# A change to a kernel

A Trainium2 kernel in raw Bass. Each change is traced through the code before it is run; then its result is given, and at the end why.

## The inputs

From the reference program:

~~~python
D_MODEL = 1024
BATCH = 1
SEQ = 512
DEPTH = 1
MEM_LEN = 256
ATT_HEADS = 16
ATT_KV_HEADS = 4
ATT_HEAD_DIM = 64
WINDOW = 128
HG_HEADS = 8
HG_DK = 128
HG_DV = D_MODEL // HG_HEADS
HG_CHUNK = 64
X_HEADS = 4
X_HEAD_DIM = D_MODEL // X_HEADS
N_GROUPS = 4
EXPERTS_PER_GROUP = 8
N_EXPERTS = N_GROUPS * EXPERTS_PER_GROUP
TOP_K = 2
EXPERT_FF = 512
EPS = 1e-6
NEG_BIG = -1e30
F_FLOOR = 1e-30
ATT_Q = ATT_HEADS * ATT_HEAD_DIM
ATT_KV = ATT_KV_HEADS * ATT_HEAD_DIM
HG_K = HG_HEADS * HG_DK
HG_V = HG_HEADS * HG_DV
IN_WIDTHS = (ATT_Q, ATT_KV, ATT_KV, HG_K, HG_K, HG_V, HG_V, D_MODEL, D_MODEL)
P_IN = ATT_Q + 2 * ATT_KV + 2 * HG_K + 2 * HG_V + 2 * D_MODEL
kernel_name = "hybrid_swa_sink_hgrn2_gated_merge_hier_moe"
_drawn_inputs = setup_inputs
def setup_inputs(seed: int = 0) -> dict:
    key = jax.random.key(seed)
    ks = jax.random.split(key, 20)
    n = jax.random.normal
    D = D_MODEL
    return {
        "x": n(ks[0], (BATCH, SEQ, D), jnp.float32),
        "mem": n(ks[1], (BATCH, MEM_LEN, D), jnp.float32),
        "mix_norm": 1.0 + 0.05 * n(ks[2], (DEPTH, D), jnp.float32),
        "w_in": n(ks[3], (DEPTH, D, P_IN), jnp.float32) * D ** -0.5,
        "b_in": 0.02 * n(ks[4], (DEPTH, P_IN), jnp.float32),
        "attn_sinks": 0.5 * n(ks[5], (DEPTH, ATT_HEADS), jnp.float32),
        "hg_lb_logits": 0.5 * n(ks[6], (DEPTH, HG_K), jnp.float32),
        "hg_out_norm": 1.0 + 0.05 * n(ks[7], (DEPTH, HG_DV), jnp.float32),
        "w_out": n(ks[8], (DEPTH, D, D), jnp.float32) * D ** -0.5,
        "cross_norm": 1.0 + 0.05 * n(ks[9], (DEPTH, D), jnp.float32),
        "mem_norm": 1.0 + 0.05 * n(ks[10], (D,), jnp.float32),
        "w_cq": n(ks[11], (DEPTH, D, D), jnp.float32) * D ** -0.5,
        "w_ckv": n(ks[12], (DEPTH, D, 2 * D), jnp.float32) * D ** -0.5,
        "w_co": n(ks[13], (DEPTH, D, D), jnp.float32) * D ** -0.5,
        "ffn_norm": 1.0 + 0.05 * n(ks[14], (DEPTH, D), jnp.float32),
        "w_router": n(ks[15], (DEPTH, D, N_GROUPS + N_EXPERTS), jnp.float32) * D ** -0.5,
        "b_router": 0.01 * n(ks[16], (DEPTH, N_GROUPS + N_EXPERTS), jnp.float32),
        "w_gate_up": n(ks[17], (DEPTH, N_EXPERTS, D, 2 * EXPERT_FF), jnp.float32) * D ** -0.5,
        "w_down": n(ks[18], (DEPTH, N_EXPERTS, EXPERT_FF, D), jnp.float32) * EXPERT_FF ** -0.5,
        "final_norm": 1.0 + 0.05 * n(ks[19], (D,), jnp.float32),
    }
def setup_inputs(seed=0):
    import zlib
    import numpy as np
    out = dict(_drawn_inputs(seed))
    spreads = {}
    factors = {'attn_sinks': 8.0,
     'cross_norm': 3.005,
     'mem_norm': 2.872,
     'ffn_norm': 2.717,
     'b_router': 6.891}
    for name, (base, spread) in spreads.items():
        noise = np.random.default_rng([zlib.crc32(name.encode()), seed]).standard_normal(out[name].shape)
        drawn = base * np.exp(spread * noise) if base else spread * noise
        out[name] = __import__('jax').numpy.asarray(drawn.astype(out[name].dtype))
    for name, factor in factors.items():
        out[name] = (out[name] * factor).astype(out[name].dtype)
    return out
~~~

## The kernel

This version passes the check below. Parts that the changes do not touch are left out, as marked.

~~~python
import numpy as np
import concourse.bass as bass
from concourse import mybir
from concourse.alu_op_type import AluOpType as ALU
from contextlib import ExitStack
F32 = mybir.dt.float32
I32 = mybir.dt.int32
U32 = mybir.dt.uint32
ACT = mybir.ActivationFunctionType
AX = mybir.AxisListType
P = 128
SEQ, D, MEM = 512, 1024, 256
NT, MT, KC = SEQ // P, MEM // P, D // P
HEADS, KVH, HD = 16, 4, 64
# ... lines 15 to 19 left out
ATT_SCALE, X_SCALE = HD ** -0.5, XD ** -0.5
# ... lines 21 to 26 left out
class Steps:
    def __init__(self, eng, sem, turn=0, per=0):
        self.eng, self.sem, self.base, self.per, self.n = eng, sem, turn * per, per, 0
    def did(self, ins):
        self.n += 1
        ins.then_inc(self.sem, 1)
    def sync(self):
        self.eng.wait_ge(self.sem, self.base + self.n)
    def link(self, ins):
        self.did(ins)
        self.sync()
    def close(self):
        assert self.n == self.per, f"{self.n} steps in a turn, not {self.per}"
class Order:
    def __init__(self, eng):
        self.eng, self.last = eng, None
    def ended(self, sem, value):
        self.last = (sem, value)
# ... lines 45 to 48 left out
def build_kernel(nc, x, mem, mix_norm, w_in, b_in, attn_sinks, hg_lb_logits, hg_out_norm, w_out, cross_norm,
                 mem_norm, w_cq, w_ckv, w_co, ffn_norm, w_router, b_router, w_gate_up, w_down, final_norm, out):
    with ExitStack() as whole:
        def sb(name, shape, dt=F32, ctx=whole):
            return ctx.enter_context(nc.sbuf_tensor(name, shape, dt))
        psum = [whole.enter_context(nc.psum_tensor(f"bank{i}", [P, 512], F32)) for i in range(8)]
        ident = sb("ident", [P, P])
# ... lines 56 to 63 left out
        bias_in, g_mix, g_mem, g_cross, g_ffn, lb_in, gn_hg = (
            cols[:, a:b] for a, b in ((0, 60), (60, 68), (68, 76), (76, 84), (84, 92), (92, 100), (100, 101)))
        x_rows = sb("x_rows", [P, NT, D])
# ... lines 67 to 78 left out
        weights_landed = {n: [whole.enter_context(nc.semaphore(f"{n}_landed{i}")) for i in range(WB)]
# ... lines 80 to 87 left out
        mem_t = sb("mem_t", [P, KC, MEM], ctx=front_scope)
# ... lines 89 to 113 left out
def setup_phase(nc, psum, v):
    g = v
    with ExitStack() as ctx:
        def sb(name, shape, dt=F32):
            return ctx.enter_context(nc.sbuf_tensor(name, shape, dt))
        def sem(name):
            return ctx.enter_context(nc.semaphore(name))
        x_t = sb("x_first", [P, KC, SEQ])
        k_mem, mem_t, h_mix, ring = g["k_mem"], g["mem_t"], g["h_mix"], g["ring"]
        x_rows = g["x_rows"]
        mem_rows = sb("mem_rows", [P, MT, D])
        squares = sb("squares", [P, D])
        diag = sb("diag", [P, NT, P])
        rstd = sb("rstd", [P, SEQ])
        ss, ln, r, a = (sb(n, [P, MT + NT]) for n in ("ss_0", "ln_0", "r_0", "a_0"))
# ... lines 129 to 133 left out
        g_mix, g_mem, lb_in = g["g_mix"], g["g_mem"], g["lb_in"]
# ... lines 135 to 137 left out
        tr_x, tr_mem, x_got, mem_got = sem("tr_x"), sem("tr_mem"), sem("x_got"), sem("mem_got")
        squared, rooted, spread, spread_mm = sem("squared"), sem("rooted"), sem("diag_set"), sem("rstd_spread")
        lb_exp, steps, h_done = sem("lb_exp"), sem("setup_steps"), sem("h_mix_set")
        mm_done, evac = sem("block_mm"), sem("block_read")
        ident, ones = g["ident"], g["ones"]
        mem_cols, x_cols = slice(0, MT), slice(MT, MT + NT)
        block = ctx.enter_context(nc.Block())
# ... lines 145 to 148 left out
                     row(92, 100, g["hg_lb_logits"][0]), row(100, 101, g["hg_out_norm"][0])]
        wide_loads = [(sinks[:], g["attn_sinks"][0].partition_broadcast(P)),
                      (v_bias[:], g["b_in"][0, C_VA:C_QH].partition_broadcast(P)),
# ... lines 152 to 157 stand in the diff
                src = columns(g["w_ckv"], n) if n < KC else columns(g["w_in"], n - KC, C_KA)
                if n >= 4:
                    sp.wait_ge(mm_done, n - 3)
                sp.dma_start(ring[:, n % 4], src).then_inc(g["ring_landed"][n % 4], 16)
            sp.dma_start(mem_rows[:], g["mem"][0].rearrange("(n p) d -> p n d", p=P)).then_inc(mem_landed, 16)
            weights(0)
            sp.dma_start(x_rows[:], g["x"][0].rearrange("(n p) d -> p n d", p=P)).then_inc(x_landed, 16)
            for n in range(1, BLOCKS):
                weights(n)
            sp.wait_ge(x_got, KC)
            sp.dma_start(g["x_kept"], x_t[:]).then_inc(x_spilled, 16)
            for q, c in enumerate((C_FH, C_QH, C_IH, C_QA, C_OG, C_GA, C_GH)):
                sp.dma_start(g["slot_at"][q], columns(g["w_in"], 0, c)).then_inc(g["win_landed"][q], 16)
            sp.wait_ge(x_spilled, 16)
        @block.scalar
        def _(act):
# ... lines 174 to 179 left out
            def root(rows, n, cols, before):
                for t in range(n):
# ... lines 182 to 184 left out
                    act.activation(squares[:], rows[:, t], ACT.Square, scale=D ** -0.5,
                                   accum_out=ss[:, c:c + 1]).then_inc(squared, 1)
                act.wait_ge(squared, before + n)
                act.activation(ln[:, cols], ss[:, cols], ACT.Ln, bias=g["eps"][:, 0:1]).then_inc(rooted, 1)
                act.wait_ge(rooted, 1 if before == 0 else 3)
                act.activation(r[:, cols], ln[:, cols], ACT.Exp, scale=-0.5).then_inc(rooted, 1)
            act.wait_ge(mem_landed, 16)
            root(mem_rows, MT, mem_cols, 0)
            act.wait_ge(steps, 2)
# ... lines 194 to 196 left out
            for k in range(KC):
                act.wait_ge(tr_x, k + 1)
                act.activation(x_t[:, k], psum[4 + k % 2][:], ACT.Copy).then_inc(x_got, 1)
        @block.gpsimd
        def _(pool):
# ... lines 202 to 223 left out
            for l in range(LEVELS):
# ... lines 225 to 229 left out
                st.did(pool.affine_select(out=lm, in_=lm, compare_op=ALU.is_ge, fill=0.0, base=h - 1,
                                          pattern=[[2 * h, 64 // h], [0, h]], channel_multiplier=-1))
        @block.tensor
        def _(pe):
            def weights_in(n):
                pe.wait_ge(g["ring_landed"][n % 4], 16 * (n // 4 + 1))
                if n >= 4:
                    pe.wait_ge(evac, n - 3)
# ... lines 238 to 243 stand in the diff
            def spread_rstd(tiles, value):
                pe.wait_ge(spread, value)
                for t in range(tiles):
                    mm = pe.matmul(psum[6][:, t * P:(t + 1) * P], ones[:], diag[:, t], start=True, stop=True)
                mm.then_inc(spread_mm, 1)
            pe.wait_ge(const, 9)
            pe.wait_ge(mem_landed, 16)
# ... lines 251 to 262 stand in the diff
            for k in range(KC):
                if k >= 2:
                    pe.wait_ge(x_got, k - 1)
                for t in range(NT):
                    mm = pe.transpose(psum[4 + k % 2][:, t * P:(t + 1) * P], x_rows[:, t, k * P:(k + 1) * P], ident[:])
# ... lines 268 to 285 left out
        def _(dve):
# ... lines 287 to 290 left out
            def root(tiles, cols, first):
                dve.wait_ge(rooted, 2 if first == 0 else 4)
                newton(dve, st, r[:, cols], a[:, cols], ss[:, cols], g["eps"][:, 0:1])
                for t in range(tiles):
                    last = dve.tensor_scalar(diag[:, t], ident[:], r[:, first + t:first + t + 1], None, ALU.mult)
                last.then_inc(spread, 1)
            root(MT, mem_cols, 0)
            dve.wait_ge(spread_mm, 1)
            st.link(dve.tensor_scalar(rstd[:, 0:MEM], psum[6][:, 0:MEM], 1.0, None, ALU.mult))
# ... lines 300 to 306 stand in the diff
            st.link(dve.tensor_tensor(lb_e[:], lb_e[:], lb[:], ALU.mult))
            st.link(dve.tensor_tensor(lb[:], lb_e[:], lb_e[:], ALU.subtract))
            pk, b = g["pack"], g["bias_in"]
            for c, col in enumerate((C_FH, C_QH, C_OG, C_GA, C_GH)):
                st.did(dve.tensor_scalar(pk[:, :, c], b[:, col // P:col // P + NJ], -1.0, None, ALU.mult))
            for c, col in enumerate((C_QH, C_QA, C_OG)):
                st.did(dve.tensor_copy(pk[:, :, 5 + c], b[:, col // P:col // P + NJ]))
            st.did(dve.tensor_copy(pk[:, :, 8], lb[:]))
# ... lines 315 to 318 left out
            def keys_out(n):
                dve.wait_ge(mm_done, n + 1)
                dve.tensor_scalar(k_mem[:, n, :], psum[n % 4][:, 0:MEM], 1.0, None, ALU.mult).then_inc(evac, 1)
# ... lines 322 to 331 left out
            for q in range(2):
                n = KC + q
                dve.wait_ge(mm_done, n + 1)
                for u in range(2):
                    src = slice(u * HD, (u + 1) * HD)
                    for half in range(2):
                        last = dve.tensor_scalar(g["k_dup"][half * HD:(half + 1) * HD, 2 * q + u], psum[n % 4][src, :],
                                                 b[src, C_KA // P + q:C_KA // P + q + 1], None, ALU.add)
                last.then_inc(evac, 1)
# ... lines 341 to 346 left out
def mixer_phase(nc, psum, g):
    ident, eps = g["ident"], g["eps"]
    with ExitStack() as ctx:
        def sb(name, shape, dt=F32, c=ctx):
            return c.enter_context(nc.sbuf_tensor(name, shape, dt))
        mix = g["mix"]
        with ExitStack() as inner:
            def t2(name, shape=(P, SEQ)):
                return [sb(f"{name}{i}", list(shape), c=inner) for i in range(2)]
            def sem(name):
                return inner.enter_context(nc.semaphore(name))
            ring = g["slot_at"]
            now = t2("now", (P, 12))
            qh, kh, bb, qa, gg, ga = (t2(n) for n in ("qh", "kh", "bb", "qa", "gg", "ga"))
# ... lines 361 to 385 left out
            q_ready, v_ready, qa_ready, og_ready = sem("q_ready"), sem("v_ready"), sem("qa_ready"), sem("og_ready")
            e_used = sem("e_used")
# ... lines 388 to 395 left out
            sinke, mst, diag, ost, om, osqd, rst, fin = (sem("sink_exp"), sem("mixer_steps"), sem("diag_mm"),
# ... lines 397 to 400 left out
            def score_at(u, n):
                bank = (SA, SB_) if n < 2 else (AL0, AL1)
                c = 0 if n == 0 else P if n == 1 else (n - 2) * 2 * P
                return bank[u], c, (P if n == 0 else 2 * P)
            tiles = [(u, n, half) for u in range(2) for n in range(NT) for half in range(2) if n or half]
            tile_no = {t: i for i, t in enumerate(tiles)}
# ... lines 407 to 412 stand in the diff
                turn(0, 0, None, 0)
                with eng.Fori(0, 3) as i:
# ... lines 415 to 418 left out
            @block.sync
            def _(sp):
                win = g["w_in"][0].rearrange("(k p) f -> p k f", p=P)
                def freed(turn, q):
                    if q != 3:
                        sp.wait_ge(blocks, NB * turn + (4 if q == 2 else q + 1))
                with sp.Fori(1, NJ) as j:
                    for q in range(NB):
                        src = win[:, :, bass.ds(sp.snap(cols[q] + j * P), P)]
                        freed(j, q)
                        sp.dma_start(ring[q], src).then_inc(landed[q], 16)
                for q in range(4):
                    sp.dma_start(g["ring"][:, q], columns(g["w_out"], q)).then_inc(g["ring_landed"][q], 16)
                for n in range(KC):
                    if n < NB:
                        freed(NJ, n)
                    else:
                        sp.wait_ge(blocks, NB * (NJ + 1) + 1)
                    sp.dma_start(ring[n % NB], columns(g["w_ckv"], KC + n)).then_inc(landed[n % NB], 16)
            @block.gpsimd
            def _(pool):
# ... lines 440 to 445 left out
                def sub(l, m, mp):
                    if l < 0:
                        pool.wait_ge(proj_done, m + 1)
                        pool.wait_ge(fin, m + 1)
# ... lines 450 to 464 left out
            def _(pe):
                pe.sem_inc(blocks, NB)
                def turn(t, par, m, kv):
                    mp = 1 - par
                    for q in range(NB):
                        if t is not None:
# ... lines 471 to 475 left out
                            bank = psum[q % 2]
# ... lines 477 to 503 left out
                def level(l, m, mp):
# ... lines 505 to 508 left out
                    bank, c0 = (AL0, AL1)[l // 2 % 2], 256 * (l % 2)
# ... lines 510 to 514 left out
                def transposes(first, last):
                    for i in range(first, last):
                        u, n, half = tiles[i]
                        bank = (SA, SB_)[i // 4 % 2]
                        src = sc[:, u, n, P * half:P * half + P]
                        mm = pe.transpose(bank[:, i % 4 * P:(i % 4 + 1) * P], src, ident[:])
                    mm.then_inc(ptr, 1)
                def piece(q, m, mp):
                    if q == 0:
# ... lines 524 to 530 stand in the diff
                            k0 = max(n - 1, 0) * P
                            mm = pe.matmul(bank[:, c:c + w], qa[mp][rows, n * P:(n + 1) * P], kcur[mp][rows, k0:k0 + w],
                                           start=True, stop=True)
                        mm.then_inc(qk, 1)
                        for c in range(NT):
                            cs = slice(c * P, (c + 1) * P)
                            mm = pe.matmul(MX0[:, cs], kh[mp][:, cs], qh[mp][:, cs], start=True, stop=True)
                        mm.then_inc(diag, 1)
# ... lines 539 to 585 left out
            def _(act):
                act.preload_act_table_set(LN_EXP_SET)
                def turn(t, par, m, kv):
                    mp = 1 - par
                    for q in range(NB):
                        if t is not None:
                            bank = psum[q % 2]
# ... lines 593 to 596 left out
                            if q == 3:
                                act.activation(qa[par][:], bank[:], ACT.Identity, bias=now[par][:, 6:7]).then_inc(qa_ready, 1)
                            elif q != 2:
                                c = (0, 1, None, None, 2, 3, 4)[q]
                                if c >= 2 or not (isinstance(t, int) and t == 0):
# ... lines 602 to 607 stand in the diff
                                act.activation(f2[:], f2[:], ACT.Ln).then_inc(lns, 1)
                        else:
                            memory_rows(q)
                        if m is not None:
                            piece(q, m, mp)
                    if t is None:
                        memory_rows(NB)
                def memory_rows(n):
                    act.wait_ge(blocks, NB * (NJ + 1) + n + 1)
                    act.wait_ge(proj_done, NJ)
                    act.activation(g["v_mem"][:, :, n * P:(n + 1) * P],
                                   psum[n % 2][:, 0:MEM].rearrange("p (t f) -> p t f", f=P), ACT.Copy).then_inc(v_got, 1)
# ... lines 620 to 622 left out
                def piece(q, m, mp):
# ... lines 624 to 628 left out
                    if q == 1:
                        act.wait_ge(mxs, m + 1)
                        act.activation(den[:], den[:], ACT.Exp).then_inc(sinke, 1)
                        for i, (u, n) in enumerate(units):
                            w = slice(P if n == 0 else 0, 2 * P)
                            act.activation(sc[:, u, n, w], sc[:, u, n, w], ACT.Exp, bias=negm[:, u, n:n + 1],
                                           accum_out=rs[:, u, n:n + 1]).then_inc(pex, 1)
# ... lines 636 to 651 left out
                    if q == 6:
                        act.wait_ge(ost, m + 1)
                        act.activation(osq[:], MX0[:], ACT.Square).then_inc(osqd, 1)
                        act.wait_ge(om, m + 1)
                        act.activation(rln[:], SA[:], ACT.Ln, bias=eps[:, 0:1]).then_inc(osqd, 1)
# ... lines 657 to 666 stand in the diff
                    if t is not None:
                        st = Steps(dve, prj, t, PROJ)
                        if not (isinstance(t, int) and t == 0):
                            dve.wait_ge(proj_done, t)
                            dve.wait_ge(fin, t)
                        dve.tensor_scalar(now[par][:], g["pack"][:, t, :], 1.0, None, ALU.mult).then_inc(cur, 1)
                        dve.tensor_scalar(kcur[par][:], g["k_dup"][:, kv, :], 1.0, None, ALU.mult)
# ... lines 674 to 680 stand in the diff
                        if m is not None:
                            piece(q, m, mp, mst_)
                    if t is not None:
                        st.close()
                    if m is not None:
                        mst_.close()
                    order.last = None
                def proj(q, t, par, st):
                    bank = psum[q % 2]
                    order.wait()
# ... lines 691 to 698 left out
                    no = (0, 1, None, None, 2, 3, 4)[q]
                    ex = e[no % 2]
                    dve.wait_ge(exps, 5 * t + no + 1)
# ... lines 702 to 704 left out
                    else:
                        first.then_inc(e_used, 1)
                        dve.wait_ge(e_used, 5 * t + no + 1)
                    if q == 0:
                        st.link(dve.reciprocal(s[:], s[:]))
                        st.link(dve.tensor_scalar(s[:], s[:], now[par][:, 9:10], None, ALU.mult))
                        dve.scalar_tensor_tensor(kh[par][:], ex[:], BIG, s[:], ALU.min, ALU.mult).then_inc(e_used, 1)
                        st.did(dve.tensor_scalar(f1[:], s[:], now[par][:, 8:9], FLOOR, ALU.add, ALU.max))
                        st.sync()
                        st.link(dve.tensor_scalar(f2[:], f1[:], LN_CUT, 1.0 / LN_CUT, ALU.min, ALU.mult))
                        dve.tensor_scalar(f1[:], f1[:], LN_CUT, None, ALU.max).then_inc(gates, 1)
                        order.ended(gates, t + 1)
                    elif q == 1:
# ... lines 718 to 736 stand in the diff
                    order.wait()
                    h = 64 >> l
                    dve.wait_ge(exd, 9 * m + l + 3)
                    if l >= 4:
                        dve.wait_ge(lev, 7 * m + l - 3)
                    dk, dq = halves(dd[l % 4], h)
                    rk, rq = halves(rr[l % 4], h)
                    kk, qq = halves(kh[mp], h)[0], halves(qh[mp], h)[1]
# ... lines 745 to 747 left out
                def add(l, m, mst_, n):
                    order.wait()
                    dve.wait_ge(lev, 7 * m + l + n)
                    bank = (AL0, AL1)[l // 2 % 2]
# ... lines 752 to 762 left out
                def piece(q, m, mp, k):
                    order.wait()
                    if q == 0:
                        dve.wait_ge(proj_done, m + 1)
                        dve.wait_ge(qk, m + 1)
                        dve.wait_ge(diag, m + 1)
                        dve.tensor_tensor(aa[:], MX0[:].rearrange("p (c t) -> p c t", t=P),
                                          ident[:].unsqueeze(1).broadcast_to([P, NT, P]), ALU.mult).then_inc(ke_r, 1)
                        for i, (u, n) in enumerate(units):
                            bank, c, w = score_at(u, n)
# ... lines 773 to 781 left out
                    if q == 1:
# ... lines 783 to 785 left out
                        order.ended(k.sem, k.base + k.n)
                        mulq(0, m, mp)
                        order.wait()
                        dve.wait_ge(ke_r, 2 * m + 2)
                    if q == 2:
# ... lines 791 to 796 left out
                        for u in range(2):
                            last = dve.tensor_tensor(sc[:, u, 1:], sc[:, u, 1:],
                                                     den[:, u, 1:].unsqueeze(2).broadcast_to([P, 3, 2 * P]), ALU.mult)
                        last.then_inc(pn, 1)
# ... lines 801 to 806 left out
                    if q == 4:
# ... lines 808 to 810 left out
                        order.wait()
                        dve.wait_ge(st_mm, m + 1)
                        for c in range(3):
                            if c == 0:
                                last = dve.tensor_copy(state[:, 0], MX0[:, 0:P])
                            else:
                                last = dve.scalar_tensor_tensor(state[:, c], state[:, c - 1],
                                                                e_b[:, c * P + P - 1:c * P + P],
                                                                MX0[:, c * P:(c + 1) * P], ALU.mult, ALU.add)
                            last.then_inc(st_up, 1)
# ... lines 821 to 825 left out
                    if q == 6:
                        dve.wait_ge(pvd, m + 1)
                        order.wait()
                        k.did(dve.tensor_tensor(tmp_att[:], MX1[:], ga[mp][:], ALU.mult))
# ... lines 830 to 835 stand in the diff
def cross_phase(nc, psum, g):
    ident, eps, mix = g["ident"], g["eps"], g["mix"]
    R = g["routing"]
    NR = NG + NE
    with ExitStack() as ctx:
        def sb(name, shape, dt=F32):
            return ctx.enter_context(nc.sbuf_tensor(name, shape, dt))
        def sem(name):
            return ctx.enter_context(nc.semaphore(name))
        def over(tile, width):
            return tile[:].rearrange("p k f -> p (k f)").rearrange("p (k t) -> p k t", t=width)
        x_t = sb("x_t", [P, KC, SEQ])
        h_rows, k_mem, v_mem, ring, x_rows = g["h_rows"], g["k_mem"], g["v_mem"], g["ring"], g["x_rows"]
# ... lines 849 to 858 left out
        ss = sb("ss_c", [P, NT, KC])
# ... lines 860 to 870 left out
        sq_rows, root_s, scaled = sem("rows_squared"), sem("root_s"), sem("h_rows_scaled")
# ... lines 872 to 879 left out
        both = ln[:, 0:NT * NE].rearrange("p (t e) -> p t e", e=NE)
        rev = sb("rev", [P, EPG])
        ROUTE_EXP = (3, 21)
        LOGITS = (psum[2], psum[3], psum[6], psum[7])
        block = ctx.enter_context(nc.Block())
        @block.sync
        def _(sp):
            def weights(n):
                sp.wait_ge(mm_done, n - 3)
                src = columns((g["w_out"], g["w_cq"], g["w_co"])[n // KC], n % KC)
                sp.dma_start(ring[:, n % 4], src).then_inc(landed[n % 4], 16)
            for n in range(4, 2 * KC):
                weights(n)
            load_gate_up(sp, g, 0, 0)
            load_down(sp, g, 0, 0)
            for n in range(2 * KC, 2 * KC + 4):
                weights(n)
            load_chunk(sp, g, 1, 1, "down")
            load_chunk(sp, g, 1, 1, "gate_up_lo")
            sp.wait_ge(scores, XH)
            load_chunk(sp, g, 1, 1, "gate_up_hi")
            for n in range(2 * KC + 4, 3 * KC):
                weights(n)
            load_chunk(sp, g, 2, 2, "gate_up_lo")
            sp.wait_ge(mm_done, 3 * KC)
            load_chunk(sp, g, 2, 2, "gate_up_hi")
            load_chunk(sp, g, 2, 2, "down")
        @block.gpsimd
        def _(pool):
            pool.iota(rev[:], [[-1, EPG]], base=EPG, channel_multiplier=0,
                      allow_small_or_imprecise_dtypes=True).then_inc(consts, 1)
            pool.wait_ge(squared, 1)
            for k in range(1, KC):
                pool.wait_ge(squared, k + 1)
                if k > 1:
                    pool.wait_ge(sq_summed, k - 1)
                pool.tensor_tensor(sq[:, 0], sq[:, 0], sq[:, k], ALU.add).then_inc(sq_summed, 1)
        @block.tensor
        def _(pe):
# ... lines 919 to 1013 left out
            route_rows(0)
            for n in range(2, KC):
# ... lines 1016 to 1027 stand in the diff
            act.dma_start(x_t[:], g["x_kept"]).then_inc(x_back, 16)
            act.dma_start(w_r[:], g["w_router"][0].rearrange("(k p) f -> p k f", p=P)).then_inc(w_r_landed, 16)
            act.dma_start(gf_row[:], g["ffn_norm"][0].partition_broadcast(P)).then_inc(gf_landed, 16)
            for k in range(KC):
                act.wait_ge(evac, k + 1)
                act.activation(hg[:, k], x_t[:, k], ACT.Copy, scale=g["g_cross"][:, k:k + 1]).then_inc(hg_set, 1)
                act.activation(sq[:, k], x_t[:, k], ACT.Square).then_inc(squared, 1)
            act.wait_ge(mean_mm, 1)
            act.activation(ln[:], psum[6][:], ACT.Ln, bias=eps[:, 0:1]).then_inc(squared, 1)
            act.wait_ge(squared, KC + 1)
            act.activation(r[:], ln[:], ACT.Exp, scale=-0.5).then_inc(squared, 1)
            for h in range(XH):
# ... lines 1040 to 1042 left out
                for t in range(NT):
                    act.activation(sc[h % 2][:, t], psum[2 + t // 2][:, t % 2 * MEM:(t % 2 + 1) * MEM], ACT.Exp,
                                   bias=mx[:, h, t:t + 1], scale=X_SCALE,
                                   accum_out=rs[:, h, t:t + 1]).then_inc(exped, 1)
# ... lines 1047 to 1053 left out
            for n in range(KC):
# ... lines 1055 to 1058 left out
                for t in range(NT if n < KC - 1 else 2):
                    if n or t:
                        act.wait_ge(sq_rows, NT * n + t)
                    act.activation(squares, here[:, t], ACT.Square, scale=D ** -0.5,
                                   accum_out=ss[:, t, n:n + 1]).then_inc(sq_rows, 1)
            act.wait_ge(root_s, 1)
            act.activation(ln_s[:], mean_s[:], ACT.Ln, bias=eps[:, 0:1]).then_inc(root_s, 1)
            act.wait_ge(root_s, 2)
            act.activation(r_s[:], ln_s[:], ACT.Exp, scale=-0.5).then_inc(root_s, 1)
            act.wait_ge(rt, 1)
            act.wait_ge(back_got_v, KC)
            for t in range(NT):
                act.activation(h_rows[:, t], h_rows[:, t], ACT.Copy, scale=r_s[:, t:t + 1]).then_inc(scaled, 1)
# ... lines 1072 to 1076 left out
        def _(dve):
# ... lines 1078 to 1107 left out
            dve.sem_inc(rooted, 1)
# ... lines 1109 to 1129 left out
            def rows_scaled(n):
                dve.wait_ge(back_got, n + 1)
                c = slice(n * P, (n + 1) * P)
                dve.tensor_tensor(h_rows[:, :, c], x_rows[:, :, c],
                                  gf_row[:, c].unsqueeze(1).broadcast_to([P, NT, P]), ALU.mult).then_inc(back_got_v, 1)
            for n in range(KC):
                residual(2 * KC + n, n)
                if n >= 1:
                    rows_scaled(n - 1)
            dve.wait_ge(back_got, KC)
            for t in range(2, NT):
                here = x_rows[:, t, D - P:]
                st.link(dve.tensor_tensor_reduce(squares_v, here, here, 1.0 / D, 0.0, ALU.mult, ALU.add,
# ... lines 1143 to 1152 stand in the diff
                last = dve.scalar_tensor_tensor(lg[:, t], LOGITS[t][:, 0:NR], r_s[:, t:t + 1], g["router_b"][:],
                                                ALU.mult, ALU.add)
            k.link(last)
# ... lines 1156 to 1159 left out
            k.did(dve.tensor_tensor(gp[:], gl, bc(g1, NG), ALU.subtract))
# ... lines 1161 to 1188 left out
            k.did(dve.tensor_tensor(R["weight_1"][:], m1[:], g1[:], ALU.mult))
            k.link(dve.tensor_tensor(t1[:], t1[:], m1[:], ALU.mult))
            k.link(dve.tensor_tensor(R["weight_2"][:], t1[:], g1[:], ALU.mult))
# ... lines 1192 to 1208 left out
def expert_phase(nc, psum, g):
    ident, h_rows = g["ident"], g["h_rows"]
    R = g["routing"]
    y_dram = nc.dram_tensor("expert_out", (NE * SEQ, D), F32, kind="Internal").ap()
    FC = FF // P
    with ExitStack() as ctx:
        def sb(name, shape, dt=F32, c=ctx):
            return c.enter_context(nc.sbuf_tensor(name, shape, dt))
        def sem(name, c=ctx):
            return c.enter_context(nc.semaphore(name))
# ... lines 1219 to 1298 left out
            def _(sp):
                def turn(e, q, w, i, j):
                    if not (isinstance(e, int) and e >= NE - WB):
                        sp.wait_ge(gu_mm, e + 1)
                        load_gate_up(sp, g, e + WB, w)
                    if not (isinstance(e, int) and (e < 1 or e - 1 >= NE - WB)):
                        sp.wait_ge(dn_mm, e)
                        load_down(sp, g, e - 1 + WB, (w - 1) % WB)
                over_experts(sp, turn)
# ... lines 1308 to 1411 left out
            def _(pool):
                pool.iota(e_base[:], [[SLOTS, NE]], base=0, channel_multiplier=0,
                          allow_small_or_imprecise_dtypes=True).then_inc(e_base_set, 1)
# ... lines 1415 to 1442 left out
def overflow_pass(nc, psum, g, v):
    R = g["routing"]
# ... lines 1445 to 1452 left out
    with ExitStack() as ctx:
        picked, gathered, xr_got, turned, got, gu_mm, ex, hid, dn_mm, y_got = (v[n] for n in (
            "picked", "gathered", "xr_got", "turned", "gath_got", "gu_mm", "ex", "hid", "dn_mm", "y_got"))
        stored, landed = v["stored"][0], {n: w[0] for n, w in g["weights_landed"].items()}
# ... lines 1457 to 1459 left out
        block = ctx.enter_context(nc.Block())
# ... lines 1461 to 1468 left out
        def _(sp):
            def turn(p, e, n):
                sp.wait_ge(stored, 32 * (n + HALF))
                load_gate_up(sp, g, e, 0)
                load_down(sp, g, e, 0)
            turns(sp, turn)
        @block.tensor
        def _(pe):
            def turn(p, e, n):
                pe.wait_ge(picked, n + NE + 1)
                gather(pe, 0, R_).then_inc(gathered, 1)
                pe.wait_ge(xr_got, n + NE + 1)
                turn_rows(pe, G).then_inc(turned, 1)
                pe.wait_ge(got, n + NE + 1)
                pe.wait_ge(landed["gate_up_lo"], 16 * (n + LOADS) + 16)
                pe.wait_ge(landed["gate_up_hi"], 16 * (n + LOADS) + 16)
                gate_up(pe, 0, 0, U, range(KC)).then_inc(gu_mm, 1)
                pe.wait_ge(hid, n + NE + 1)
                turn_hidden(pe, 0, T).then_inc(hid_turned, 1)
                pe.wait_ge(hid_got, n + NE + 1)
                pe.wait_ge(landed["down"], 16 * (n + LOADS) + 16)
                down(pe, 0, 0, Y).then_inc(dn_mm, 1)
            turns(pe, turn)
        @block.scalar
        def _(act):
            act.preload_act_table_set(LN_EXP_SET)
            def turn(p, e, n):
                act.wait_ge(gathered, n + NE + 1)
                act.activation(xr[:], R_[:], ACT.Copy).then_inc(xr_got, 1)
                act.wait_ge(turned, n + NE + 1)
                act.activation(xg[:].rearrange("p c h s -> p (c h s)"), G[:], ACT.Copy).then_inc(got, 1)
                act.wait_ge(gu_mm, n + NE + 1)
                act.activation(ee[:], U[:, 0:FF // 2], ACT.Exp, scale=-1.0).then_inc(ex, 1)
                act.wait_ge(hid_turned, n + NE + 1)
                take_hidden(act, 0, T).then_inc(hid_got, 1)
                act.wait_ge(dn_mm, n + NE + 1)
                act.activation(yy[:], Y[:], ACT.Copy).then_inc(y_got, 1)
                row = bass.ds(act.snap((n + NE) * SLOTS), SLOTS)
                act.wait_ge(y_got, n + NE + 1)
                store_halves(act, row, yy, stored)
                act.wait_ge(stored, 32 * (n + HALF) + 32)
            turns(act, turn)
        @block.vector
        def _(dve):
            def turn(p, e, n):
                st = Steps(dve, used, n, 5)
                dve.wait_ge(stored, 32 * (n + HALF))
                st.link(dve.tensor_scalar(at_pass[:, 0], g["slot_row"][:, 0:NE], 0.0, None, ALU.mult))
                st.link(dve.tensor_tensor(at_pass[:], R["at_slot"][:], g["pass_first"][:, :, bass.ds(p, 1)].broadcast_to(
                    [P, NT, NE]), ALU.subtract))
                pick(dve, e, 0, at_pass).then_inc(picked, 1)
                gate, up = (U[:, c * 256:c * 256 + 256] for c in (0, 1))
                dve.wait_ge(ex, n + NE + 1)
                st.link(dve.tensor_scalar(ee[:], ee[:], BIG, 1.0, ALU.min, ALU.add))
                st.link(dve.reciprocal(ee[:], ee[:]))
                st.link(dve.tensor_tensor(hh[:], gate, ee[:], ALU.mult))
                st.close()
                dve.tensor_tensor(hh[:], hh[:], up, ALU.mult).then_inc(hid, 1)
                dve.wait_ge(hid, n + NE + 1)
            turns(dve, turn)
def finish_phase(nc, psum, g, y_dram):
    x_rows, eps, R = g["x_rows"], g["eps"], g["routing"]
    with ExitStack() as ctx:
        def sb(name, shape, dt=F32):
            return ctx.enter_context(nc.sbuf_tensor(name, shape, dt))
        def sem(name):
            return ctx.enter_context(nc.semaphore(name))
        y1, y2 = g["weights"][0][0], g["weights"][1][0]
# ... lines 1537 to 1546 stand in the diff
                for t in range(NT):
                    for y, row in ((y1, R["row_1"]), (y2, R["row_2"])):
                        pool.indirect_dma_start(out=y[:, t, :], out_offset=None, in_=table,
                                                in_offset=bass.IndirectOffsetOnAxis(ap=row[:, t:t + 1], axis=0)
                                                ).then_inc(got[t], 16)
            longest = pool.value_load(R["longest"][0:1, 0:1], min_val=0, max_val=SEQ - 1)
            with pool.If(longest >= SLOTS):
                rows_of(y_dram[:, :])
            with pool.Else():
                rows_of(y_dram[0:NE * SLOTS, :])
        @block.sync
        def _(sp):
            sp.dma_start(final_g[:], g["final_norm"].partition_broadcast(P)).then_inc(g_landed, 16)
            for t in range(NT):
# ... lines 1561 to 1600 stand in the diff
def kernel(**inputs):
    import concourse.bacc as bacc
    from concourse.bass_utils import run_bass_kernel_spmd
# ... lines 1604 to 1613 left out
~~~

## The check

Each version is built for the chip and then run in the instruction-level simulator with its race detector on. The run must end, and the outputs must be finite and agree with the reference within bounds. A version can fail by a data race, a semaphore race, a deadlock, NaN or inf, wrong values, a read of memory that it has not written, or a refusal by the build. The simulator fills memory that was never written with NaN and refuses most reads of bytes that still belong to an earlier tile. The race detector takes semaphore waits and drains, with what follows from them, as order. Queue order serves between TensorE's matmuls and transposes, except in the row-tile case below; on another engine it does not order a compute instruction's write after an earlier compute instruction's read, whatever the distance. It also counts as data races, when nothing orders them, two engines on one PSUM bank and 32-partition quadrant, reads included; two matmuls from different row tiles of one tiling mode into one bank and quadrant; and two Pool instructions in which different Q7 cores both read or both write the same 16 partitions, the cores being counted from each operand's start partition. A wait on an engine's compute instruction covers its earlier compute instructions. Most reads of SBUF or PSUM bytes last written under another tensor's name are refused, padding included.

## Change 1, to the kernel above

~~~diff
--- before.py
+++ after.py
@@ -152,6 +152,7 @@
                       (g["router_b"][:], g["b_router"][0].partition_broadcast(P)),
                       (g["i_bias"], g["b_in"][0, C_IH:C_OG].partition_broadcast(P))]
         BLOCKS = KC + 4
+        MEM_BANKS = (4, 5, 2, 3)
         @block.sync
         def _(sp):
             def weights(n):
@@ -238,6 +239,8 @@
             def memory_keys(n):
                 weights_in(n)
                 for k in range(KC):
+                    if n == 0:
+                        pe.wait_ge(mem_got, k + 1)
                     mm = pe.matmul(psum[n % 4][:, 0:MEM], ring[:, n % 4, k], mem_t[:, k], start=(k == 0),
                                    stop=(k == KC - 1))
                 mm.then_inc(mm_done, 1)
@@ -251,12 +254,11 @@
             for k in range(KC):
                 for t in range(MT):
                     c = k % 2 * MEM + t * P
-                    mm = pe.transpose(psum[k // 2][:, c:c + P], mem_rows[:, t, k * P:(k + 1) * P], ident[:])
+                    mm = pe.transpose(psum[MEM_BANKS[k // 2]][:, c:c + P], mem_rows[:, t, k * P:(k + 1) * P], ident[:])
                 mm.then_inc(tr_mem, 1)
             pe.wait_ge(rows_landed, 16 * len(row_loads))
             pe.transpose(psum[7][:, 0:101], small_rows[:], ident[0:101, 0:101]).then_inc(cols_tr, 1)
             spread_rstd(MT, 1)
-            pe.wait_ge(mem_got, KC)
             memory_keys(0)
             memory_keys(1)
             pe.wait_ge(x_landed, 16)
@@ -300,7 +302,7 @@
             for k in range(KC):
                 dve.wait_ge(tr_mem, k + 1)
                 c = k % 2 * MEM
-                dve.scalar_tensor_tensor(mem_t[:, k], psum[k // 2][:, c:c + MEM], g_mem[:, k:k + 1],
+                dve.scalar_tensor_tensor(mem_t[:, k], psum[MEM_BANKS[k // 2]][:, c:c + MEM], g_mem[:, k:k + 1],
                                          rstd[:, 0:MEM], ALU.mult, ALU.mult).then_inc(mem_got, 1)
             dve.wait_ge(lb_exp, 1)
             st.link(dve.reciprocal(lb[:], lb_e[:]))
@@ -407,6 +409,7 @@
             def halves(tile, h):
                 v = tile[:].rearrange("p (b i) -> p b i", i=2 * h)
                 return v[:, :, 0:h], v[:, :, h:2 * h]
+            PROJ, MIX, BANKS_READ = 12, 25, 24
             block = inner.enter_context(nc.Block())
             cols = (C_FH, C_QH, C_IH, C_QA, C_OG, C_GA, C_GH)
             def turns(eng, turn):
@@ -524,7 +527,7 @@
                         pe.wait_ge(proj_done, m + 1)
                         pe.wait_ge(cur2, m + 1)
                         pe.wait_ge(qa_ready, m + 1)
-                        pe.wait_ge(fin, m + 1)
+                        pe.wait_ge(mst, MIX * m + BANKS_READ)
                         for u, n in units:
                             bank, c, w = score_at(u, n)
                             rows = slice(u * HD, (u + 1) * HD)
@@ -602,6 +605,14 @@
                                     act.wait_ge(e_used, 5 * t + c - 1)
                                 act.activation(e[c % 2][:], bank[:], ACT.Exp, bias=now[par][:, c:c + 1],
                                                scale=-1.0).then_inc(exps, 1)
+                                if q == 1:
+                                    if not (isinstance(t, int) and t == 0):
+                                        act.wait_ge(fin, t)
+                                    act.activation(qh[par][:], bank[:], ACT.Identity,
+                                                   bias=now[par][:, 5:6]).then_inc(q_ready, 1)
+                                if q == 4:
+                                    act.activation(gg[par][:], bank[:], ACT.Identity,
+                                                   bias=now[par][:, 7:8]).then_inc(og_ready, 1)
                             if q == 0:
                                 act.wait_ge(gates, t + 1)
                                 act.activation(f1[:], f1[:], ACT.Ln).then_inc(lns, 1)
@@ -657,10 +668,10 @@
                         act.wait_ge(osqd, 3 * m + 2)
                         act.activation(rms[:], rln[:], ACT.Exp, scale=-0.5).then_inc(osqd, 1)
                 turns(act, turn)
-            PROJ, MIX = 11, 25
             @block.vector
             def _(dve):
                 dve.sem_inc(fin, 1)
+                dve.sem_inc(mst, MIX)
                 order = Order(dve)
                 def turn(t, par, m, kv):
                     mp = 1 - par
@@ -674,7 +685,7 @@
                         dve.tensor_scalar(vcur[par][:], g["v_kv"][:, :, bass.ds(kv * HD, HD)], 1.0, None,
                                           ALU.mult).then_inc(cur2, 1)
                         dve.wait_ge(cur, t + 1)
-                    mst_ = Steps(dve, mst, m, MIX) if m is not None else None
+                    mst_ = Steps(dve, mst, m + 1, MIX) if m is not None else None
                     for q in range(NB):
                         if t is not None:
                             proj(q, t, par, st)
@@ -718,19 +729,19 @@
                         dve.wait_ge(lns, 2 * t + 2)
                         st.did(dve.tensor_tensor(f1[:], f1[:], f2[:], ALU.add))
                         st.link(dve.reciprocal(s[:], s[:]))
-                        dve.scalar_tensor_tensor(qh[par][:], bank[:], now[par][:, 5:6], s[:], ALU.add,
-                                                 ALU.mult).then_inc(q_ready, 1)
+                        dve.wait_ge(q_ready, t + 1)
+                        st.did(dve.tensor_tensor(qh[par][:], qh[par][:], s[:], ALU.mult))
                         st.did(dve.tensor_tensor_scan(bb[par][:], g["chunk_keep"][:], f1[:], 0.0, ALU.mult, ALU.add))
                         order.ended(prj, st.base + st.n)
                     elif q == 4:
-                        dve.tensor_scalar(gg[par][:], bank[:], now[par][:, 7:8], None, ALU.add).then_inc(og_ready, 1)
-                        order.ended(og_ready, t + 1)
+                        order.ended(e_used, 5 * t + no + 1)
                     elif q == 5:
                         st.did(dve.reciprocal(ga[par][:], s[:]))
                         order.ended(prj, st.base + st.n)
                     elif q == 6:
                         st.link(dve.tensor_tensor(s[:], s[:], f1[:], ALU.mult))
                         st.link(dve.reciprocal(s[:], s[:]))
+                        dve.wait_ge(og_ready, t + 1)
                         dve.tensor_tensor(gg[par][:], gg[par][:], s[:], ALU.mult).then_inc(proj_done, 1)
                         order.ended(proj_done, t + 1)
                 def mulq(l, m, mp):
@@ -830,6 +841,7 @@
                         dve.wait_ge(osqd, 3 * m + 3)
                         newton(dve, k, rms[:], rln[:], SA[:], eps[:, 0:1])
                         k.link(dve.scalar_tensor_tensor(oo[:], MX0[:], g["gn_hg"][:, 0:1], rms[:], ALU.mult, ALU.mult))
+                        assert k.n == BANKS_READ, k.n
                         k.link(dve.tensor_tensor(oo[:], oo[:], gg[mp][:], ALU.mult))
                         dve.tensor_tensor(mix[:, m, :], oo[:], tmp_att[:], ALU.add).then_inc(fin, 1)
                 turns(dve, turn)
@@ -1016,12 +1028,17 @@
                 dense(2 * KC + n, o_x)
                 route_rows(n - 1)
             route_rows(KC - 1)
+            def keep_warm(n):
+                for _ in range(n):
+                    pe.matmul(psum[1][:], ident[:], x_t[:, 0], start=True, stop=True)
+            keep_warm(9)
             pe.wait_ge(chosen, 1)
             pe.matmul(psum[0][:, 0:NE], g["tri"][:], both[:, 0], start=True, stop=True)
             pe.matmul(psum[0][:, NE:NT * NE], g["tri"][:], both[:, 1:NT], start=True, stop=False)
             for u in range(NT - 1, 0, -1):
                 mm = pe.matmul(psum[0][:, u * NE:NT * NE], g["ones"][:], both[:, 0:NT - u], start=False, stop=(u == 1))
             mm.then_inc(counts, 1)
+            keep_warm(2)
         @block.scalar
         def _(act):
             act.preload_act_table_set(LN_EXP_SET)
@@ -1143,10 +1160,10 @@
                                                  ss[:, t, KC - 1:KC]))
             dve.wait_ge(sq_rows, NT * KC - 2)
             dve.tensor_reduce(mean_s[:], ss[:], AX.X, ALU.add).then_inc(root_s, 1)
+            rows_scaled(KC - 1)
             dve.wait_ge(root_s, 3)
             newton(dve, st, r_s[:], a_s[:], mean_s[:], eps[:, 0:1])
             k = Steps(dve, rt)
-            rows_scaled(KC - 1)
             dve.wait_ge(logits_mm, KC)
             dve.wait_ge(consts, 1)
             for t in range(NT):
@@ -1537,10 +1554,16 @@
         final_g = sb("final_g", [P, D])
         sqf = sb("sqf", [P, D])
         ss, lnf, rf, af = (sb(n, [P, NT]) for n in ("ss", "lnf", "rf", "af"))
+        ss_half = sb("ss_half", [P, NT, 2])
+        ON_PE = (2, 3)
+        diag = sb("diag_w", [P, len(ON_PE), 2, P])
         got = [sem(f"rows_back{t}") for t in range(NT)]
-        g_landed, summed, sq_done, steps, done, stored = (
-            sem(n) for n in ("g_landed", "summed", "sq_done", "fin_steps", "fin_done", "out_stored"))
+        g_landed, summed, sq_done, steps, done, stored, diag_set, pe_summed = (
+            sem(n) for n in ("g_landed", "summed", "sq_done", "fin_steps", "fin_done", "out_stored", "diag_set",
+                             "pe_summed"))
         block = ctx.enter_context(nc.Block())
+        def sum_banks(t):
+            return [psum[2 * ON_PE.index(t) + n] for n in range(2)]
         @block.gpsimd
         def _(pool):
             def rows_of(table):
@@ -1561,40 +1584,69 @@
                 sp.wait_ge(done, t + 1)
                 sp.dma_start(g["out"][0].rearrange("(n p) d -> n p d", p=P)[t], y2[:, t]).then_inc(stored, 16)
             sp.wait_ge(stored, 16 * NT)
+        @block.tensor
+        def _(pe):
+            for t in ON_PE:
+                for n, bank in enumerate(sum_banks(t)):
+                    pe.matmul(bank[:], g["ident"][:], x_rows[:, t, n * 512:(n + 1) * 512], start=True, stop=False)
+            pe.wait_ge(diag_set, 1)
+            for t in ON_PE:
+                pe.wait_ge(got[t], 32)
+                for n, bank in enumerate(sum_banks(t)):
+                    for u, y in enumerate((y1, y2)):
+                        mm = pe.matmul(bank[:], diag[:, ON_PE.index(t), u], y[:, t, n * 512:(n + 1) * 512], start=False,
+                                       stop=(u == 1))
+                    mm.then_inc(pe_summed, 1)
         @block.vector
         def _(dve):
             k = Steps(dve, steps)
+            for t in ON_PE:
+                for u, w in enumerate((R["weight_1"], R["weight_2"])):
+                    last = dve.tensor_scalar(diag[:, ON_PE.index(t), u], g["ident"][:], w[:, t:t + 1], None, ALU.mult)
+            last.then_inc(diag_set, 1)
             dve.wait_ge(g_landed, 16)
             def total(t):
                 dve.wait_ge(got[t], 32)
-                k.did(dve.tensor_scalar(y1[:, t], y1[:, t], R["weight_1"][:, t:t + 1], None, ALU.mult))
-                k.sync()
-                k.link(dve.scalar_tensor_tensor(y1[:, t], y2[:, t], R["weight_2"][:, t:t + 1], y1[:, t], ALU.mult,
+                k.link(dve.scalar_tensor_tensor(y1[:, t], y1[:, t], R["weight_1"][:, t:t + 1], x_rows[:, t], ALU.mult,
                                                 ALU.add))
-                dve.tensor_tensor(x_rows[:, t], x_rows[:, t], y1[:, t], ALU.add).then_inc(summed, 1)
+                dve.scalar_tensor_tensor(x_rows[:, t], y2[:, t], R["weight_2"][:, t:t + 1], y1[:, t], ALU.mult,
+                                         ALU.add).then_inc(summed, 1)
             def scaled(t):
-                dve.wait_ge(sq_done, 3 * t + 3)
+                dve.wait_ge(sq_done, 5 * t + 5)
                 c = slice(t, t + 1)
                 newton(dve, k, rf[:, c], af[:, c], ss[:, c], eps[:, 0:1])
-                dve.scalar_tensor_tensor(y2[:, t], x_rows[:, t], rf[:, c], final_g[:], ALU.mult,
-                                         ALU.mult).then_inc(done, 1)
+                if t in ON_PE:
+                    for n, bank in enumerate(sum_banks(t)):
+                        half = slice(n * 512, (n + 1) * 512)
+                        last = dve.scalar_tensor_tensor(y2[:, t, half], bank[:], rf[:, c], final_g[:, half], ALU.mult,
+                                                        ALU.mult)
+                else:
+                    last = dve.scalar_tensor_tensor(y2[:, t], x_rows[:, t], rf[:, c], final_g[:], ALU.mult, ALU.mult)
+                last.then_inc(done, 1)
+            total(0)
+            total(1)
             for t in range(NT):
-                total(t)
-                if t:
-                    scaled(t - 1)
-            scaled(NT - 1)
+                scaled(t)
         @block.scalar
         def _(act):
             act.preload_act_table_set(LN_EXP_SET)
             for t in range(NT):
                 c = slice(t, t + 1)
-                act.wait_ge(summed, t + 1)
-                if t:
-                    act.wait_ge(sq_done, 3 * t)
-                act.activation(sqf[:], x_rows[:, t], ACT.Square, scale=D ** -0.5, accum_out=ss[:, c]).then_inc(sq_done, 1)
-                act.wait_ge(sq_done, 3 * t + 1)
+                if t in ON_PE:
+                    halves = [bank[:] for bank in sum_banks(t)]
+                else:
+                    act.wait_ge(summed, t + 1)
+                    halves = [x_rows[:, t, n * 512:(n + 1) * 512] for n in range(2)]
+                for n, half in enumerate(halves):
+                    if t in ON_PE:
+                        act.wait_ge(pe_summed, 2 * ON_PE.index(t) + n + 1)
+                    act.activation(sqf[:, n * 512:(n + 1) * 512], half, ACT.Square, scale=D ** -0.5,
+                                   accum_out=ss_half[:, t, n:n + 1]).then_inc(sq_done, 1)
+                act.wait_ge(sq_done, 5 * t + 2)
+                act.activation(ss[:, c], ss_half[:, t, 0:1], ACT.Identity, bias=ss_half[:, t, 1:2]).then_inc(sq_done, 1)
+                act.wait_ge(sq_done, 5 * t + 3)
                 act.activation(lnf[:, c], ss[:, c], ACT.Ln, bias=eps[:, 0:1]).then_inc(sq_done, 1)
-                act.wait_ge(sq_done, 3 * t + 2)
+                act.wait_ge(sq_done, 5 * t + 4)
                 act.activation(rf[:, c], lnf[:, c], ACT.Exp, scale=-0.5).then_inc(sq_done, 1)
 _INS = ["x", "mem", "mix_norm", "w_in", "b_in", "attn_sinks", "hg_lb_logits", "hg_out_norm", "w_out", "cross_norm",
         "mem_norm", "w_cq", "w_ckv", "w_co", "ffn_norm", "w_router", "b_router", "w_gate_up", "w_down", "final_norm"]
~~~

### Trace

1. Hunks in diff order.
- Setup: memory transposes go to banks `MEM_BANKS = (4, 5, 2, 3)`; `memory_keys(0)` waits `mem_got` per chunk instead of once for `KC`.
- Mixer: `PROJ` 11→12; `mst` starts at 25 with base `m + 1`; PE waits `mst` at `MIX*m + 24` instead of `fin`; ACT takes `qh` and `gg` out of PSUM and increments `q_ready` and `og_ready`.
- Cross: `keep_warm` matmuls into `psum[1]`; `rows_scaled(KC - 1)` moves ahead of `newton`.
- Finish: tiles 2 and 3 are summed on PE in banks 0-3; new `diag_w`, `ss_half`, `diag_set`, `pe_summed`; `sq_done` counts 5 per tile.

2. Setup banks. Chunks k=0,1 land in bank 4, 2,3 in bank 5, 4,5 in bank 2, 6,7 in bank 3. DVE reads begin after `dve.wait_ge(spread_mm, 1)`, and that increment follows every memory transpose on PE, so no transpose writes while DVE reads. Meanwhile `memory_keys(0)` writes bank 0 and `memory_keys(1)` bank 1, which DVE is not reading. Are x transposes into banks 4 and 5 safe? At n=0, k=7 PE has waited `mem_got` 8, so all eight bank reads are over before later PE work, banks 2 and 3 included.

3. Does the per-chunk wait cover n=1? PE has passed `mem_got` 8 during n=0, so n=1 reads a complete `mem_t`. For n=0, matmul k waits for k+1, exactly the increment of the instruction that wrote `mem_t[:, k]`. DVE needs `tr_mem` and `spread_mm`, both issued earlier on PE, ACT's `rooted`, and the column vectors, so no cycle arises.

4. Step counts. In `proj` q=1 the old `qh` instruction incremented `q_ready` only; it is now `st.did`, one more: 12. At q=4 the removed instruction was not an `st` step. In `piece` q=6, `k.link` of `oo*gg` is the last of 25, since only the `fin` add follows and no later piece exists. The count just before it is 24, which meets `assert k.n == BANKS_READ`.

5. `mst` values. At m=0 PE waits 24; the initial `sem_inc` gives 25. At m=1 it waits 49: turn 0 starts at 25, its 24th step makes 49. At m=7 it waits 199, the 24th step of turn 6 (175+24). All increments are DVE's, in one stream.

6. Is a bank still in use at step 24? Step 24 reads `MX0`; `newton` read `SA` before it; `tmp_att` read `MX1` before it. ACT's reads of `MX0` and `SA` precede `osqd` 3m+3, which DVE awaited. The two remaining DVE instructions touch `oo`, `gg`, `tmp_att`, `mix`, all SBUF. A wait on step 24 covers DVE's earlier reads, so the banks are free.

7. What else leaned on PE's `fin` wait? In the last turn t is None, so DVE's own `fin` wait is absent, and `tmp_att` and `oo` are rewritten after the turn-6 `fin` instruction read them. The Trainium skill page on VectorE says the drain does not make same-engine dependencies safe, so a wait is needed. Pool still does `pool.wait_ge(fin, m + 1)` in `sub` for l<0; its differences feed the exponentials counted in `exd`, and `mulq` waits `exd` from `9 * m + l + 3`, well before q=6. The lines joining Pool to ACT are left out, but the exponentials need those differences. In other turns DVE waits `fin, t` itself. `rms` is read by step 24, and its bytes, as `dd[0]`, are rewritten in the next turn by Pool and ACT only behind Pool's `fin` wait.

8. ACT writing `qh[par]` and `gg[par]`. Previous users belong to m=t-2, whose end makes `fin` = t. ACT waits `fin, t` at q=1 and so also covers q=4. At t=0 it skips, with nothing earlier. At t=1 the initial 1 meets it. DVE waits `q_ready` t+1 before `qh*s` and `og_ready` t+1 before `gg*s`, so the first reads have a writer. `now[par]` columns 5 and 7 are read by ACT; DVE overwrites them two turns later, after these same waits.

9. Are projection banks freed too early? Both the exponential and the Identity read happen on ACT, and `q_ready` or `og_ready` comes with the later one. DVE no longer reads bank 1 for q=1 or bank 0 for q=4. PE's waits there are left out; the old values t+1 per turn still mean the last bank read. At q=4 `order.ended(e_used, 5 * t + no + 1)` names a value already awaited in the `else` branch.

10. `keep_warm`. `psum[1]` is written after `route_rows(KC - 1)`, which depends on the last residual rows being evacuated, so dense readers of either parity are done. What follows reads LOGITS banks 2, 3, 6, 7 and counts in bank 0. `x_t[:, 0]` was finished long before. The helper bodies are left out; nothing printed accesses bank 1 then.

11. `rows_scaled(KC - 1)` earlier: `back_got` KC and `sq_rows` NT*KC-2 have been awaited. It writes only `h_rows`; ACT's in-place scaling waits `back_got_v` KC and `rt`. Nothing in between reads `h_rows` for its value on DVE.

12. Finish, PE. Tile 2 uses banks 0,1 and tile 3 banks 2,3, one group per bank: `start=True` with ident·x, then two diagonal products, `stop` on the second. Diagonals transpose to themselves, giving x + w1·y1 + w2·y2. `x_rows` of tiles 2,3 is not written by DVE; `diag` follows `diag_set`; y follows `got[t]` 32. `pe_summed` runs 1,2 for tile 2 and 3,4 for tile 3, as ACT waits.

13. Finish, ACT. Per tile: squares 1,2, Identity 3, Ln 4, Exp 5. `sqf` rewrites without the old wait: is the earlier write ordered? ACT waited 5t+2 to 5t+4 in the previous tile, beyond both squares. `ss_half` columns are distinct and written before Identity reads them.

14. Finish, DVE. `scaled(2)` waits `sq_done` 15: ACT has read both banks, and PE has finished with y2 through `pe_summed`, so overwriting `y2[:, 2]` is ordered. During it ACT and PE use banks 2,3 only. Each instruction has a single PSUM input. For tiles 0,1, `x_rows` goes through `summed` to ACT and back by `sq_done`. Growth is 2 KiB plus 32 bytes.

15. No fault is certain on the printed lines. The riskiest access is the last-turn rewrite of `tmp_att` and `oo` without PE's `fin` wait; Pool's `fin, m + 1` followed through `exd` closes it. Forecast: the version should pass, with residual doubt over bank use in left-out helpers.

Verdict before the run: it passes the check (chance of passing: 86 in 100).

### Result

The version passed the check.

## Why change 1 passed

A near version failed with a data race:

~~~text
PsumBankConflict: PSUM bank conflict (core 0): PE WRITE(bank0) and the earlier DVE READ(bank0) both use PSUM bank 0, partitions 0-31, and nothing orders them: the earlier instruction is DVE instruction #11 and engine PE is only synchronized with DVE instructions through #10.
[cut]
~~~

From that version to this one:

~~~diff
--- before.py
+++ after.py
@@ -153,4 +153,5 @@
                       (g["i_bias"], g["b_in"][0, C_IH:C_OG].partition_broadcast(P))]
         BLOCKS = KC + 4
+        MEM_BANKS = (4, 5, 2, 3)
         @block.sync
         def _(sp):
@@ -254,5 +255,5 @@
                 for t in range(MT):
                     c = k % 2 * MEM + t * P
-                    mm = pe.transpose(psum[k // 2][:, c:c + P], mem_rows[:, t, k * P:(k + 1) * P], ident[:])
+                    mm = pe.transpose(psum[MEM_BANKS[k // 2]][:, c:c + P], mem_rows[:, t, k * P:(k + 1) * P], ident[:])
                 mm.then_inc(tr_mem, 1)
             pe.wait_ge(rows_landed, 16 * len(row_loads))
@@ -302,5 +303,5 @@
                 dve.wait_ge(tr_mem, k + 1)
                 c = k % 2 * MEM
-                dve.scalar_tensor_tensor(mem_t[:, k], psum[k // 2][:, c:c + MEM], g_mem[:, k:k + 1],
+                dve.scalar_tensor_tensor(mem_t[:, k], psum[MEM_BANKS[k // 2]][:, c:c + MEM], g_mem[:, k:k + 1],
                                          rstd[:, 0:MEM], ALU.mult, ALU.mult).then_inc(mem_got, 1)
             dve.wait_ge(lb_exp, 1)
~~~

The tightest spot is the early start of `memory_keys(0)`. For DVE, its first matmul waits only `pe.wait_ge(mem_got, k + 1)`, 1 for k=0, and writes `psum[n % 4]`, bank 0, while DVE has seven chunks of `mem_t` left to take from PSUM. `MEM_BANKS = (4, 5, 2, 3)` keeps those chunks out of bank 0. By k=7, PE has waited for 8, so `memory_keys(1)` in bank 1 and the x transposes in banks 4 and 5 come after every one of these reads.

In the near version `psum[k // 2]` put chunks 0 and 1 in bank 0. `mem_got` 1 covers DVE's read of chunk 0; the read of chunk 1 is still unordered when the matmul writes. The message names a PE write and a DVE read of bank 0, synchronized through #10 but not #11. Likely #10 reads chunk 0 and #11 chunk 1. Before the change, `pe.wait_ge(mem_got, KC)` ahead of `memory_keys(0)` protected the same banks.

The deciding rule is the checker's: two engines on one bank and quadrant need an order, reads included. The Trainium skill's PSUM page reports a hardware error for such a pair on trn2, even at disjoint columns. Neither version was run on a chip.

The trace in hindsight. The forecast was right. Step 2 decided it: `memory_keys(0)` writes bank 0, "which DVE is not reading", and k=7 has waited for `mem_got` 8. Step 3 matched each wait to its chunk.

One false statement, in step 7: the VectorE page says the drain "does not make same-engine dependencies safe". The page says that of read-after-write only; the rewrite at issue is a write after a read, for which the check's own queue rule asks an order. The conclusion that a wait is needed stands.

Steps 7, 9 and 10 leaned on left-out lines: the link from Pool to `exd`, PE's projection waits, and the bank 1 users. The pass settles these doubts for the checker only.

To carry over. When one wait for all chunks is split into a wait per chunk, check that the first early PSUM write does not land in a bank that still holds chunks another engine has yet to read.
